# A change to a kernel

A Trainium2 kernel in Tile. Each change is traced through the code before it is run; then its result is given, and at the end why.

## The inputs

From the reference program:

~~~python
D_MODEL = 1024
BATCH = 1
SEQ = 1024
DEPTH = 2
DEC_BATCH = 8
DEC_SEQ = 8
PAST_LEN = 8192
PAGE_SIZE = 128
N_MIXERS = 2
N_A_LAYERS = (DEPTH + 1) // 2
N_B_LAYERS = DEPTH // 2
D_RNN = D_MODEL
RG_BLOCKS = 16
RG_BW = D_RNN // RG_BLOCKS
CONV_W = 4
RG_C = 8.0
GLA_HEADS = 4
GLA_DK = D_MODEL // 2
GLA_DV = D_MODEL
GLA_HK = GLA_DK // GLA_HEADS
GLA_HV = GLA_DV // GLA_HEADS
GLA_RANK = 16
GLA_TAU = 16.0
GLA_CHUNK = 64
GLA_IN = 2 * GLA_DK + 2 * GLA_DV + GLA_RANK
N_MEM = 256
XA_HEADS = 4
XA_HD = D_MODEL // XA_HEADS
D_FF = 4 * D_MODEL
EPS = 1e-6
kernel_name = "hybrid_rglru_gla_memxattn_step"
~~~

The reference program's inputs, by name, type and shape:

~~~text
x_prompt: float32 [1, 1024, 1024]
x_sample: float32 [8, 8, 1024]
mem_prompt: float32 [1, 256, 1024]
state_rglru_h: float32 [1, 8, 1024]
state_rglru_conv: float32 [1, 8, 3, 1024]
state_gla_S: float32 [1, 8, 4, 128, 256]
cache_mem_k: float32 [2, 8, 256, 4, 256]
cache_mem_v: float32 [2, 8, 256, 4, 256]
norm_mix_g: float32 [2, 1024]
norm_xa_g: float32 [2, 1024]
norm_mem_g: float32 [2, 1024]
norm_mlp_g: float32 [2, 1024]
final_norm_g: float32 [1024]
rg_w_in: float32 [1, 1024, 2048]
rg_conv_w: float32 [1, 4, 1024]
rg_conv_b: float32 [1, 1024]
rg_w_a: float32 [1, 16, 64, 64]
rg_b_a: float32 [1, 1024]
rg_w_x: float32 [1, 16, 64, 64]
rg_b_x: float32 [1, 1024]
rg_lambda: float32 [1, 1024]
rg_w_out: float32 [1, 1024, 1024]
gla_w_in: float32 [1, 1024, 3088]
gla_w_a2: float32 [1, 16, 512]
gla_b_a: float32 [1, 512]
gla_norm_g: float32 [1, 256]
gla_w_out: float32 [1, 1024, 1024]
xa_wq: float32 [2, 1024, 1024]
xa_wk: float32 [2, 1024, 1024]
xa_wv: float32 [2, 1024, 1024]
xa_wo: float32 [2, 1024, 1024]
mlp_w1: float32 [2, 1024, 4096]
mlp_w2: float32 [2, 4096, 1024]
~~~

## The kernel

This version passes the check below. Parts that the changes do not touch are left out, as marked.

~~~python
import types
from contextlib import ExitStack
import concourse.bass as bass
import concourse.tile as tile
from concourse import mybir
from concourse.masks import make_identity
F32 = mybir.dt.float32
R32 = mybir.dt.float32r
U8 = mybir.dt.uint8
AF = mybir.ActivationFunctionType
OP = mybir.AluOpType
AX = mybir.AxisListType
D = 1024
NK = D // 128
EPS = 1e-6
COL = [0, 384, 768]
WID = [384, 384, 320]
PRO = [384, 384, 256]
NC = len(COL)
TILES = [[(0, 0, 128), (1, 128, 128), (2, 256, 128)], [(3, 0, 128), (4, 128, 128), (5, 256, 128)],
         [(6, 0, 128), (7, 128, 128), (8, 256, 64)]]
PTILES = [[t for t in ts if t[2] == 128] for ts in TILES]
MAXW = max(WID)
V_MIX, V_XA, V_MEM, V_MLP, V_FIN = 0, 2, 4, 6, 8
V_CW, V_CB, V_BA, V_BX, V_LAM, V_H0, V_CS, V_GB, V_GN = 9, 13, 14, 15, 16, 17, 25, 49, 50
V_N = 51
UNITS = {"kv": 32, "rg": 24, "xa": 16, "ml": 64, "gl": 32}
def f32(ap):
    return ap.bitcast(F32)
def strided(ap, dims):
    return bass.AP(tensor=ap.tensor, offset=ap.offset, ap=[list(ap.ap[0])] + [list(d) for d in dims])
class Step:
    def __init__(self, tc, a, ctx):
        self.tc, self.nc, self.a, self.ctx = tc, tc.nc, a, ctx
        pool = lambda name, bufs=1, **kw: ctx.enter_context(tc.tile_pool(name=name, bufs=bufs, **kw))
# ... lines 36 to 51 left out
    def ps(self, tag, bufs):
        return self.pp.tile([128, 512], F32, name=tag, tag=tag, bufs=bufs)
    def pa(self):
        return self.ps("pa", 2)
    def pb(self):
        return self.ps("pb", 3)
    def pm(self):
        return self.ps("pm", 3)
    def small(self, tag, cols, bufs=4):
        return self.sp.tile([128, cols], F32, name=tag, tag=tag, bufs=bufs)
    def new_phase(self, name, more_raw=0):
        self.more_raw = more_raw
        self.phase_end += UNITS[name[:2]]
        if self.phase_stack is not None:
            self.phase_stack.close()
        self.phase_stack = ExitStack()
        self.ph = self.phase_stack.enter_context(self.tc.tile_pool(name=name, bufs=1))
    def t(self, tag, shape, dtype=F32, bufs=1):
        return self.ph.tile(shape, dtype, name=tag, tag=tag, bufs=bufs)
    def mm3(self, out, lh, ll, rh, rl, first, last):
        mm = self.nc.tensor.matmul
        mm(out, lh, rh, start=first, stop=False)
        mm(out, lh, rl, start=False, stop=False)
        self.last_mm = mm(out, ll, rh, start=False, stop=last)
    def unit_list(self):
        a, u = self.a, []
        def cols(w, c0):
            for half in range(2):
                u.append(("in", w[half * 512:half * 512 + 512, c0:c0 + 256].rearrange("(k p) m -> p k m", p=128)))
        def pair(w, c0, c1):
            for half in range(2):
                r = slice(half * 512, half * 512 + 512)
                u.append(("two", (w[r, c0:c0 + 128].rearrange("(k p) m -> p k m", p=128),
                                  w[r, c1:c1 + 128].rearrange("(k p) m -> p k m", p=128))))
        def rows(w, r0):
            for i in range(2):
                u.append(("out", w[r0 + i * 128:r0 + i * 128 + 128, :]))
# ... lines 89 to 111 left out
    RING = 4
    def pump(self, loads=None, also=None):
        nc = self.nc
        while True:
# ... lines 116 to 119 left out
            if n < len(self.units) and (own or more) and (loads is None or n < loads):
                self.raw_at[n] = "raw" if own else "more"
                if own:
                    raw = self.wp.tile([128, 1024], F32, name="raw", tag="raw", bufs=1)
# ... lines 124 to 143 left out
            if n < self.n_load and loads is None and (n < self.RING or n - self.RING in self.freed):
                raw = self.raws.pop(n)
                del self.raw_at[n]
                hi = self.wp.tile([128, 1024], R32, name="whi", tag="whi", bufs=self.RING)
                lo = self.wp.tile([128, 1024], R32, name="wlo", tag="wlo", bufs=self.RING)
# ... lines 149 to 158 left out
    def get(self):
        out = []
        self.pump()
        for _ in range(2):
            n = self.n_get
            assert n in self.ready, (n, self.n_split, self.n_load)
            hi, lo = self.ready.pop(n)
            out.append((n, hi, lo))
            self.n_get += 1
        return out
    def free(self, us):
        for n, _, _ in us:
            self.freed.add(n)
        self.pump()
    def between_halves(self):
        self.mid = [(n - 1, fn) for n, fn in self.mid]
        if self.mid and self.mid[0][0] <= 0:
            self.mid.pop(0)[1]()
    def pop(self):
        if self.pend:
            self.pend.pop(0)()
    def need(self, c, norm):
        while self.normed[c] != norm:
            assert self.pend, (c, norm)
            self.pop()
    def need_rstd(self, c, norm):
        while self.rstd_done[c] != norm:
            assert self.mid, (c, norm)
            self.mid.pop(0)[1]()
    def gemm_in(self, us, c, banks=None):
# ... lines 189 to 201 left out
        return p
    def gemm_tok(self, us, c, t0, tw, out):
        for half, (_, hi, lo) in enumerate(us):
            hv, lv = (t.rearrange("p (k m) -> p k m", k=4) for t in (hi, lo))
            for kk in range(4):
                k = half * 4 + kk
                xs = slice(t0, t0 + tw)
                mm = self.nc.tensor.matmul
                mm(out, self.xh[c][:, k, xs], hv[:, kk, :], start=k == 0, stop=False)
                mm(out, self.xh[c][:, k, xs], lv[:, kk, :], start=False, stop=False)
                mm(out, self.xl[c][:, k, xs], hv[:, kk, :], start=False, stop=k == 7)
    def gemm_out(self, us, hT, c, norm=None, last=False):
        nc, w = self.nc, WID[c]
        hh, hl = hT
        per = 512 // w
# ... lines 217 to 236 left out
    def queue_out(self, us, hT, c, norm):
        self.pend.append(lambda: self.gemm_out(us, hT, c, norm, c == NC - 1))
    def hidden(self):
        hh = self.hp.tile([128, 2, MAXW], R32, name="hh", tag="hh", bufs=2)
        hl = self.hp.tile([128, 2, MAXW], R32, name="hl", tag="hl", bufs=2)
        return hh, hl
    def norm_tile(self, c, m, norm):
        nc, w = self.nc, WID[c]
        x = self.x[c][:, m, :]
        if m == 0:
            self.acc[c] = self.sp.tile([128, MAXW], F32, name="acc", tag="acc", bufs=2)
            nc.scalar.activation(self.acc[c][:, :w], x, AF.Square)
        else:
            sq = self.sp.tile([128, MAXW], F32, name="sq", tag="sq", bufs=2)
# ... lines 251 to 260 left out
    def norm_end(self, c, norm):
        self.normed[c] = norm
        if norm != V_FIN:
            self.mid.append((2, lambda: self.rstd_sum(c, norm)))
        elif c == 0:
            self.mid.append((1, lambda: self.tok_sum(0)))
            self.last_pieces()
        elif c == NC - 1:
            self.rstd_sum(c, norm)
    def inv_rms(self, out, ms, rows, cols):
        nc = self.nc
        t = self.small("irms", 4)
        r, cs = out[:rows], slice(0, cols)
        nc.scalar.activation(t[:rows, cs], ms, AF.Ln, bias=self.eps[:rows, :])
        nc.scalar.activation(r, t[:rows, cs], AF.Exp, scale=-0.5)
        u = self.small("irms2", 4)
        nc.vector.scalar_tensor_tensor(u[:rows, cs], ms, EPS, r, op0=OP.add, op1=OP.mult)
        nc.vector.tensor_mul(u[:rows, cs], u[:rows, cs], r)
        nc.vector.tensor_scalar(u[:rows, cs], u[:rows, cs], -0.5, 1.5, op0=OP.mult, op1=OP.add)
        nc.vector.tensor_mul(r, r, u[:rows, cs])
    def rstd_sum(self, c, norm):
# ... lines 282 to 288 left out
        else:
            ah, al = (self.sp.tile([128, MAXW], R32, name=n, tag="sq", bufs=2)[:, :w] for n in ("ah", "al"))
# ... lines 291 to 296 left out
        u = self.sp.tile([128, MAXW], F32, name="nu", tag="acc", bufs=2)[:, :w]
# ... lines 298 to 306 left out
    def rstd_col(self, c, norm):
        nc = self.nc
        p = self.pm()
        for i, (j, t0, tw) in enumerate(TILES[c]):
            nc.tensor.matmul(p[:tw, i:i + 1], self.rstd[c][:, t0:t0 + tw], self.ident[:, 0:1], start=True, stop=True)
        j0, n = TILES[c][0][0], len(PTILES[c])
        nc.vector.tensor_copy(self.rtok[:, j0:j0 + n], p[:, 0:n])
        if c == NC - 1:
            nc.vector.tensor_copy(self.rtok[:64, 8:9], p[:64, n:n + 1])
        self.rstd_done[c] = norm
    def in_order(self, mm):
        if self.last_mm is not None:
            self.tc.add_manual_dep(mm.ins, self.last_mm.ins.name, mybir.DependencyInfo(
                mybir.DependencyClass.NoSync, mybir.DependencyReason.DATA), reason="order")
    def tok_sum(self, c):
        nc = self.nc
        p = self.pm()
        for i, (j, t0, tw) in enumerate(TILES[c]):
            mm = nc.tensor.matmul(p[:tw, i:i + 1], self.acc[c][:, t0:t0 + tw], self.ones, start=True, stop=True)
            if i == 0:
                self.in_order(mm)
        j0, n = TILES[c][0][0], len(PTILES[c])
        self.inv_rms(self.rtok[:, j0:j0 + n], p[:, 0:n], 128, n)
    def tok_row(self, c):
        nc, w = self.nc, WID[c]
        p = self.pm()
        for i, (j, t0, tw) in enumerate(TILES[c]):
            mm = nc.tensor.transpose(p[:, t0:t0 + tw], self.rtok[:tw, j:j + 1].to_broadcast([tw, 128]), self.ident[:tw, :tw])
            if i == 0:
                self.in_order(mm)
        nc.scalar.copy(self.rstd[c], p[:, :w])
    def on_pool(self, c, m):
        return c < 2 and m % (4, 2)[c] == 0
    def piece(self, c, m):
        nc, w = self.nc, WID[c]
        x = self.x[c][:, m, :]
        if self.on_pool(c, m):
            nc.gpsimd.tensor_mul(x, x, self.rstd[c])
        else:
            mul = nc.vector.scalar_tensor_tensor(x, x, self.vec[:, m, V_FIN:V_FIN + 1], self.rstd[c], op0=OP.mult, op1=OP.mult)
            if c == 1:
                self.tc.add_manual_dep(mul.ins, self.last_acc.ins.name, mybir.DependencyInfo(
                    mybir.DependencyClass.NoSync, mybir.DependencyReason.DATA), reason="order")
        if m % 2:
            nc.sync.dma_start(self.a.yT[:, m - 1:m + 1, COL[c]:COL[c] + w], self.x[c][:, m - 1:m + 1, :])
    def last_pieces(self):
        do = lambda m: lambda: self.piece(0, m)
        no = lambda: None
        first = [no, lambda: self.tok_row(0), no, do(0), do(1), do(2), do(4), do(3)]
        then = [do(5), no, do(6), no, lambda: self.tok_sum(1), do(7), lambda: self.tok_row(1), no]
        self.between = {(c, m): fn for c, fns in ((1, first), (2, then)) for m, fn in enumerate(fns)}
    def finish(self, c):
        for m in range(NK):
            self.piece(c, m)
            if m in (2, 3):
                self.piece(1, m + 4)
    def table(self, ins=None):
        load = self.nc.scalar.preload_act_table_set("natural_log_exp_and_others")
        if ins is not None:
            self.tc.add_manual_dep(load.ins, ins.ins.name, mybir.DependencyInfo(
                mybir.DependencyClass.NoSync, mybir.DependencyReason.DATA), reason="table")
    def consts(self):
        nc, a, cp = self.nc, self.a, self.cp
        self.ident = cp.tile([128, 128], F32, name="ident")
        make_identity(nc, self.ident)
        self.ones_r = cp.tile([128, 128], R32, name="ones_r")
# ... lines 373 to 375 left out
        self.eps = cp.tile([128, 1], F32, name="eps")
        nc.vector.memset(self.eps, EPS)
        self.rtok = cp.tile([128, 9], F32, name="rtok")
        self.vec = cp.tile([128, NK, V_N], F32, name="vec")
        nc.sync.dma_start(self.vec, a.vec)
        self.table()
        self.x = [self.xp.tile([128, NK, WID[c]], F32, name=f"x{c}") for c in range(NC)]
        self.xh = [self.xp.tile([128, NK, WID[c]], R32, name=f"xh{c}") for c in range(NC)]
        self.xl = [self.xp.tile([128, NK, WID[c]], R32, name=f"xl{c}") for c in range(NC)]
        self.rstd = [self.xp.tile([128, WID[c]], F32, name=f"rstd{c}") for c in range(NC)]
        self.acc = [None] * NC
    def mem_kv(self):
# ... lines 388 to 395 left out
        def parts(l, k):
            g = self.vec[:, k, V_MEM + l:V_MEM + l + 1]
            h = hi[l][:, k, :256]
            nc.scalar.activation(h, memT[:, k, :], AF.Copy, scale=g)
            nc.vector.scalar_tensor_tensor(lo[l][:, k, :256], memT[:, k, :], g, f32(h), op0=OP.mult, op1=OP.subtract)
        for k in range(NK):
            parts(0, k)
        acc = self.sp.tile([128, MAXW], F32, name="acc", tag="acc", bufs=2)[:, :256]
        nc.scalar.activation(acc, memT[:, 0, :], AF.Square)
        for k in range(1, NK):
            sq = self.sp.tile([128, MAXW], F32, name="sq", tag="sq", bufs=2)[:, :256]
# ... lines 407 to 410 left out
        def mem_rms():
            p = self.pm()
            for mt in range(2):
                nc.tensor.matmul(p[:, mt:mt + 1], acc[:, mt * 128:mt * 128 + 128], self.ones, start=True, stop=True)
            self.inv_rms(rs, p[:, 0:2], 128, 2)
            p = self.pm()
            for mt in range(2):
                nc.tensor.transpose(p[:, mt * 128:mt * 128 + 128], rs[:, mt:mt + 1].to_broadcast([128, 128]), self.ident)
            nc.scalar.copy(rsb, p[:, :256])
        tiles = [(c, m) for c in range(NC) for m in range(NK)]
        def fill(n, cs=NC - 1):
            for _ in range(n):
                if not tiles or tiles[0][0] >= cs:
                    break
                c, m = tiles.pop(0)
                if m == 4 and c + 1 < NC:
                    self.load_x(c + 1)
                self.norm_tile(c, m, V_MIX)
                if m == NK - 1:
                    self.norm_end(c, V_MIX)
        n = 0
        for l in range(2):
            for is_v in range(2):
                for h in range(4):
                    us = self.get()
                    if n == 0:
                        self.load_x(0)
                    ps = self.pb if n % 2 else self.pa
                    p = [ps(), ps()]
                    for half, (_, wh, wl) in enumerate(us):
                        hv, lv = (t.rearrange("p (k m) -> p k m", k=4) for t in (wh, wl))
                        for m in range(2):
                            sl = slice(m * 128, m * 128 + 128)
                            for kk in range(4):
                                first, last = half == 0 and kk == 0, half == 1 and kk == 3
                                xh, xl = hi[l][:, half * 4 + kk, :256], lo[l][:, half * 4 + kk, :256]
                                o = p[m][:, :256]
                                if is_v:
                                    mm = nc.tensor.matmul
                                    mm(o, xh[:, sl], hv[:, kk, :], start=first, stop=False)
                                    mm(o, xh[:, sl], lv[:, kk, :], start=False, stop=False)
                                    mm(o, xl[:, sl], hv[:, kk, :], start=False, stop=last)
                                else:
                                    self.mm3(o, hv[:, kk, sl], lv[:, kk, sl], xh, xl, first, last)
                    self.free(us)
                    if n == 0:
                        mem_rms()
                    s = self.hp.tile([128, 2, MAXW], F32, name="kvo", tag="hl" if n % 2 else "hh", bufs=2)[:, :, :256]
                    for m in range(2):
                        if is_v:
                            nc.scalar.activation(s[:, m, :], p[m][:, :256], AF.Copy, scale=rs[:, m:m + 1])
                        else:
                            nc.vector.tensor_mul(s[:, m, :], p[m][:, :256], rsb)
                    nc.gpsimd.dma_start((a.mem_v if is_v else a.mem_kT)[l, h].rearrange("(t p) c -> p t c", p=128), s)
                    n += 1
                    if l == 0:
# ... lines 467 to 470 left out
    def load_x(self, c):
        nc, a = self.nc, self.a
        for m in range(0, NK, 4):
            nc.sync.dma_start(self.x[c][:, m:m + 4, :], a.xT[:, m:m + 4, COL[c]:COL[c] + WID[c]])
    def rg_consts(self):
        nc = self.nc
        lam = self.vec[:, :, V_LAM]
        t = lambda n: self.cp.tile([128, 8], F32, name=n)
# ... lines 479 to 495 left out
    def rg_gate_w(self, g):
        nc, a = self.nc, self.a
        hi = self.t("gwh", [128, 2, 2, 128], R32)
        lo = self.t("gwl", [128, 2, 2, 128], R32)
        for f in range(2):
            raw = self.sp.tile([128, MAXW], F32, name="gw", tag="sq", bufs=2)
            w = raw[:, :256].rearrange("p (q j) -> p q j", q=2)
            nc.gpsimd.memset(raw[:, :256], 0.0)
            for q, src in enumerate((a.rg_w_a[0], a.rg_w_x[0])):
                for s in range(2):
                    nc.sync.dma_start(w[s * 64:s * 64 + 64, q, s * 64:s * 64 + 64], src[4 * g + 2 * f + s])
            nc.scalar.copy(hi[:, f], w)
            nc.vector.tensor_sub(lo[:, f], w, f32(hi[:, f]))
        return hi, lo
    def rg(self, next_norm):
# ... lines 511 to 515 left out
        def Y(us, us_o, g, c):
# ... lines 517 to 524 left out
            if (g, c) == (3, NC - 1):
                self.table(gelu)
            nc.vector.tensor_mul(z, z, xc.pop(c)[:, :, :w])
            hT = self.hidden()
            nc.scalar.copy(hT[0][:, :, :w], z)
            nc.vector.tensor_sub(hT[1][:, :, :w], z, f32(hT[0][:, :, :w]))
            self.queue_out(us_o, hT, c, next_norm if g == 3 else None)
        def X(us, g, c):
            self.need(c, V_MIX)
# ... lines 534 to 540 left out
            for f in range(2):
                ff = 2 * g + f
                s = self.t("xs", [128, 3 + MAXW], F32, 2)
                if c == 0:
                    nc.vector.memset(s[:, 0:3], 0.0)
                else:
                    nc.gpsimd.tensor_copy(s[:, 0:3], halo[:, f, :])
                nc.vector.tensor_mul(s[:, 3:3 + pw], p[f][:, :pw], self.rstd[c][:, :pw])
                nc.gpsimd.tensor_copy(halo[:, f, :], s[:, pw:pw + 3])
                parts = [(lambda j, s=s: s[:, j:j + pw], xc[c][:, f, :pw])]
                if c == NC - 1:
                    sv = s[:, 259:347].rearrange("p (b t) -> p b t", b=8)
                    nc.gpsimd.tensor_copy(sv[:, :, 0:3], self.vec[:, ff, V_CS:V_CS + 24].rearrange("p (b j) -> p b j", b=8))
                    nc.vector.tensor_mul(sv[:, :, 3:11], p[f][:, 256:320].rearrange("p (b t) -> p b t", b=8),
                                         self.rstd[c][:, 256:320].rearrange("p (b t) -> p b t", b=8))
                    parts.append((lambda j, sv=sv: sv[:, :, j:j + 8], xc[c][:, f, 256:320].rearrange("p (b t) -> p b t", b=8)))
                    nc.gpsimd.tensor_copy(self.stage[:, ff, 0:24].rearrange("p (b j) -> p b j", b=8), sv[:, :, 8:11])
                    nc.gpsimd.tensor_copy(self.stage[:, ff, 24:27], s[:, 256:259])
                todo.append((ff, parts))
            for ff, parts in todo:
                for src, dst in parts:
                    nc.vector.tensor_scalar(dst, src(0), self.vec[:, ff, V_CW:V_CW + 1], self.vec[:, ff, V_CB:V_CB + 1],
                                            op0=OP.mult, op1=OP.add)
                    for j in range(1, 4):
                        nc.vector.scalar_tensor_tensor(dst, src(j), self.vec[:, ff, V_CW + j:V_CW + j + 1], dst,
                                                       op0=OP.mult, op1=OP.add)
            ch = self.t("xch", [128, 2, MAXW], R32, 1)
            cl = self.t("xcl", [128, 2, MAXW], R32, 1)
            nc.scalar.copy(ch[:, :, :w], xc[c][:, :, :w])
            nc.vector.tensor_sub(cl[:, :, :w], xc[c][:, :, :w], f32(ch[:, :, :w]))
            xcs[c] = (ch, cl)
        def G(gw, g, c):
            w = WID[c]
            gh, gl = gw
            ch, cl = xcs.pop(c)
            h = xc[c][:, :, :w]
            r, i, e = (self.t(n, [128, 2, MAXW])[:, :, :w] for n in ("rt", "it", "et"))
            for f in range(2):
                for d, q, v in ((r, 0, V_BA), (i, 1, V_BX)):
                    p = self.pm()
                    self.mm3(p[:, :w], gh[:, f, q, :], gl[:, f, q, :], ch[:, f, :w], cl[:, f, :w], True, True)
                    nc.scalar.activation(d[:, f], p[:, :w], AF.Sigmoid, bias=self.vec[:, 2 * g + f, v:v + 1])
            nc.vector.tensor_mul(i, i, h)
            for f in range(2):
                sc = slice(2 * g + f, 2 * g + f + 1)
                nc.scalar.activation(e[:, f], r[:, f], AF.Exp, scale=self.m8[:, sc])
                nc.scalar.activation(r[:, f], r[:, f], AF.Tanh, scale=self.p8[:, sc])
# ... lines 588 to 599 left out
            for f in range(2):
                ff = 2 * g + f
                nc.vector.tensor_tensor_scan(h[:, f], e[:, f], i[:, f], 0.0 if c == 0 else self.hl_prev[:, ff:ff + 1],
                                             OP.mult, OP.add)
            if c < NC - 1:
                nc.gpsimd.tensor_copy(self.hl_prev[:, 2 * g:2 * g + 2], h[:, :, PRO[c] - 1])
            else:
                st = self.stage[:, 2 * g:2 * g + 2, :]
                nc.gpsimd.tensor_copy(st[:, :, 35], h[:, :, 255])
                nc.gpsimd.tensor_copy(st[:, :, 27:35], h[:, :, 256:320].rearrange("p f (b t) -> p f b t", b=8)[:, :, :, 7])
        for g in range(4):
            self.pop()
            us_x = self.get()
            us_o = []
            X(us_x, g, 0)
            gw = self.rg_gate_w(g)
            self.pop()
            X(us_x, g, 1)
            self.pop()
            G(gw, g, 0)
            us_y = self.get()
# ... lines 621 to 626 left out
            Y(us_y, us_o, g, 2)
        nc.gpsimd.dma_start(a.rg_state, self.stage)
    def mlp(self, l, next_norm):
        nc = self.nc
        norm = V_MLP + l
        self.new_phase(f"mlp{l}", 1)
        self.wide_out = True
        for g in range(16):
            if g == 15:
                self.wide_out = False
            ua = ub = None
            outs = []
            for c in range(NC):
# ... lines 640 to 651 left out
                nc.scalar.activation(r, r, AF.Square)
                nc.scalar.copy(hh[:, :, :w], r)
                nc.vector.tensor_sub(hl[:, :, :w], r, f32(hh[:, :, :w]))
                self.pop()
                if c == 0:
                    ub = self.get()
                self.queue_out(ub, (hh, hl), c, next_norm if g == 15 else None)
    def xattn(self, l, next_norm):
        nc, a = self.nc, self.a
        norm = V_XA + l
        self.new_phase(f"xa{l}")
        qs = self.t("qs", [128, 2, 8, 32])
        nc.gpsimd.memset(qs, 0.0)
        st = {}
        def split(ch, cl, src):
            nc.scalar.copy(ch, src)
            nc.vector.tensor_sub(cl, src, f32(ch))
        def load(src, tag="kvt", bufs=8):
            t = self.t(tag, [128, 2, 256], F32, bufs)
            nc.sync.dma_start(t, src.rearrange("(t p) c -> p t c", p=128))
            return t
        def load_split(src, tag):
            raw = load(src, "kvr", 1)
            hi = self.t(tag + "h", [128, 2, 256], R32)
            lo = self.t(tag + "l", [128, 2, 256], R32)
            split(hi, lo, raw)
            return hi, lo
        def Q(h, c):
# ... lines 680 to 687 left out
            for f in range(2):
                nc.vector.scalar_tensor_tensor(q[:, f, :], p[f][:, :pw], 1.0 / 16.0, self.rstd[c][:, :pw],
                                               op0=OP.mult, op1=OP.mult)
                if c == NC - 1:
                    v8 = lambda ap: ap.rearrange("p (b t) -> p b t", b=8)
                    nc.vector.scalar_tensor_tensor(qs[:, f, :, 0:8], v8(p[f][:, 256:320]), 1.0 / 16.0,
                                                   v8(self.rstd[c][:, 256:320]), op0=OP.mult, op1=OP.mult)
            qh = self.t("qh", [128, 2, MAXW], R32)[:, :, :pw]
            ql = self.t("ql", [128, 2, MAXW], R32)[:, :, :pw]
            split(qh, ql, q)
            st["q"] = (qh, ql)
        def softmax(p, out):
            mx = self.small("mx", 2)
            sm = self.small("smx", 2)
            n = out.shape[1]
            pv = p[:, :n * 256].rearrange("p (t m) -> p t m", t=n)
            nc.vector.tensor_reduce(mx[:, :n], pv, AX.X, OP.max, negate=True)
            for t in range(n):
                nc.scalar.activation(out[:, t, :], pv[:, t, :], AF.Exp, bias=mx[:, t:t + 1], accum_out=sm[:, t:t + 1])
            nc.vector.reciprocal(sm[:, :n], sm[:, :n])
            for t in range(n):
                nc.vector.tensor_scalar(out[:, t, :], out[:, t, :], sm[:, t:t + 1], None, op0=OP.mult)
        def scores(h, c):
# ... lines 711 to 713 left out
            P = self.t("P", [128, 3, 256])
            for b in range(0, n, 2):
                p = self.pm()
                for t in range(b, min(b + 2, n)):
                    o = p[:, (t - b) * 256:(t - b) * 256 + 256]
                    ts = slice(t * 128, t * 128 + 128)
                    for dt in range(2):
                        mm = nc.tensor.matmul
                        mm(o, qh[:, dt, ts], kh[:, dt, :], start=dt == 0, stop=False)
                        mm(o, qh[:, dt, ts], kl[:, dt, :], start=False, stop=False)
                        mm(o, ql[:, dt, ts], kh[:, dt, :], start=False, stop=dt == 1)
                softmax(p, P[:, b:min(b + 2, n), :])
            st["P", c] = P
        def p_trans(h, c):
            P = st.pop(("P", c))
            pw = PRO[c]
            hh, hl = self.hidden()
            for mt in range(2):
                p = self.pm()
                for t in range(pw // 128):
                    nc.tensor.transpose(p[:, t * 128:t * 128 + 128], P[:, t, mt * 128:mt * 128 + 128], self.ident)
                split(hh[:, mt, :pw], hl[:, mt, :pw], p[:, :pw])
            st["PT"] = (hh, hl)
        def p_v(h, c):
            pw = PRO[c]
            ph_, pl = st.pop("PT")
            vh, vl = st["v"]
            hT = self.hidden()
            for dt in range(2):
                p = self.pm()
                ds = slice(dt * 128, dt * 128 + 128)
                for mt in range(2):
                    self.mm3(p[:, :pw], vh[:, mt, ds], vl[:, mt, ds], ph_[:, mt, :pw], pl[:, mt, :pw], mt == 0, mt == 1)
                split(hT[0][:, dt, :pw], hT[1][:, dt, :pw], p[:, :pw])
            return hT
        def eight(cache, h):
            return [load(cache[l, b, h]) for b in range(8)]
        def dots(out, lhs, rhs):
            for o in range(2):
                for s in range(2):
                    for i in range(4):
                        nc.tensor.matmul(out[i * 32:i * 32 + 32, o * 256:o * 256 + 256], lhs(o, s, i),
                                         rhs[o * 4 + i][:, s, :], start=s == 0, stop=s == 1)
        def turn(src):
            p = self.pm()
            for s in range(2):
                for o in range(2):
                    nc.tensor.transpose(p[:, s * 256 + o * 128:s * 256 + o * 128 + 128], src[:, o, s * 128:s * 128 + 128],
                                        self.ident)
            return p.rearrange("p (s o c) -> p s o c", s=2, o=2)
        def sample_s(h, keys):
            st["s"] = self.pb()
            dots(st["s"], lambda o, s, i: qs[:, s, o * 4 + i, :], keys)
        def sample_p(h):
            P = self.t("P", [128, 3, 256])[:, 0:2, :]
            softmax(st.pop("s"), P)
            return P
        def sample_v(h, P, vals, hT):
            p = turn(P)
            pt = self.t("pt", [128, 2, 2, 128])
            nc.scalar.copy(pt, p)
            so = self.pb()
            dots(so, lambda o, s, i: pt[:, s, o, i * 32:i * 32 + 32], vals)
            ot = self.t("q", [128, 2, MAXW])[:, :, 0:256]
            nc.vector.tensor_copy(ot, so.rearrange("p (a b) -> p a b", a=2))
            p = turn(ot)
            for s in range(2):
                view = lambda t: t[:, s, 256:320].rearrange("p (o i t) -> p o i t", o=2, i=4)
                split(view(hT[0]), view(hT[1]), p[:, s].rearrange("p o (i c) -> p o i c", i=4)[:, :, :, 0:8])
# ... lines 783 to 785 left out
        Q(0, 0)
        self.pop()
        scores(0, 0)
        for n, (h, c) in enumerate(items):
            if c == 0:
                st["v"] = load_split(a.mem_v[l, h], "v")
                uo = None
            nxt = items[n + 1] if n + 1 < len(items) else None
            tail = c == NC - 1
            if c == NC - 2:
                keys = eight(a.cache_kT, h)
            if nxt:
                self.need(nxt[1], norm)
                Q(*nxt)
            p_trans(h, c)
            if tail:
                sample_s(h, keys)
                vals = eight(a.cache_v, h)
                P = sample_p(h)
            else:
                self.pop()
            hT = p_v(h, c)
            if nxt:
                if nxt[1] == 0:
                    st["k"] = load_split(a.mem_kT[l, nxt[0]], "k")
                scores(*nxt)
            if tail:
                sample_v(h, P, vals, hT)
                self.pop()
            if uo is None:
                uo = self.get()
            self.queue_out(uo, hT, c, next_norm if h == 3 else None)
    def gla(self, next_norm):
        nc, a = self.nc, self.a
        norm = V_MIX + 1
        self.new_phase("gla")
        w_in = a.gla_w_in[0]
        one = self.t("one", [128, 128])
        nc.gpsimd.memset(one, 1.0)
        smask8 = self.t("smask8", [128, 64])
        nc.gpsimd.memset(smask8, 1.0)
        nc.gpsimd.memset(smask8.rearrange("p (n t) -> p n t", t=8)[:, :, 0], 0.0)
        tri = self.t("tt", [128, MAXW], F32, 2)[:, :128]
        nc.gpsimd.affine_select(tri, one, pattern=[[1, 128]], compare_op=OP.is_ge, fill=0.0, base=0, channel_multiplier=-1)
        pmask = self.t("pmask", [128, 128], U8)
        nc.gpsimd.tensor_copy(pmask, tri)
        blk = self.t("blk", [64, 8])
        nc.gpsimd.affine_select(blk, one[:64, :8], pattern=[[-8, 8]], compare_op=OP.is_ge, fill=0.0, base=0, channel_multiplier=1)
        nc.gpsimd.affine_select(blk, blk, pattern=[[8, 8]], compare_op=OP.is_ge, fill=0.0, base=7, channel_multiplier=-1)
        tri8 = self.t("ki", [128, MAXW])[:64, :64]
        nc.gpsimd.tensor_mul(tri8.rearrange("p (b t) -> p b t", b=8), tri[:64, :64].rearrange("p (b t) -> p b t", b=8),
                             blk[:, :, None].to_broadcast([64, 8, 8]))
        smk = self.t("smk", [64, 64], U8)
        nc.gpsimd.tensor_copy(smk, tri8)
        atts = [self.t(f"att{i}", [128, 128]) for i in range(3)]
        att8 = self.t("att8", [64, 64])
        for t in atts + [att8]:
            nc.gpsimd.memset(t, 0.0)
        qm = self.t("qm", [128, 8, 32])
        nc.gpsimd.memset(qm, 0.0)
        awr = self.t("tt", [128, MAXW], F32, 2)[:, :128].rearrange("p (k m) -> p k m", k=NK)
        nc.sync.dma_start(awr, w_in[:, 3072:3088].rearrange("(k p) m -> p k m", p=128))
        awp = self.t("gt", [128, 2, MAXW], R32).rearrange("p f t -> p (f t)").rearrange("p (k m) -> p k m", k=NK)
        av = awp.rearrange("p k (r m) -> p k r m", r=3)
        wide = awr[:, :, None, :].to_broadcast([128, NK, 3, 16])
        nc.scalar.copy(av[:, :, :, 0:16], wide)
        nc.vector.tensor_sub(av[:, :, :, 16:32], wide, f32(av[:, :, :, 0:16]))
        vo = [self.t(f"vo{j}", [128, 256]) for j in range(9)]
        aT, Z, S, s0s = {}, {}, {}, {}
        ss = self.t("oss", [128, 9])
        ro = self.t("oro", [128, 9])
        def a_lo(c):
            w = WID[c]
            p = self.pm()
            for k in range(NK):
                nc.tensor.matmul(p[:96, :w], awp[:, k, :], self.xh[c][:, k, :], start=k == 0, stop=False)
                nc.tensor.matmul(p[:96, :w], awp[:, k, :], self.xl[c][:, k, :], start=False, stop=k == NK - 1)
            self.need_rstd(c, norm)
            tag = "sq" if c < 2 else "acc"
            aT[c] = self.sp.tile([128, MAXW], R32, name="aT", tag=tag, bufs=2)[:96, :w]
            t = self.t("tt", [128, MAXW], F32, 2)[:96, :w]
            nc.vector.tensor_mul(t, p[:96, :w], self.rstd[c][:96, :])
            nc.scalar.copy(aT[c], t)
            nc.vector.tensor_sub(aT[c][32:64, :], t[32:64, :], f32(aT[c][32:64, :]))
        def z_chain(h, c):
            w = WID[c]
            if c == 0:
                raw = self.t("wa2r", [96, 128])
                for i in range(6):
                    nc.sync.dma_start(raw[i * 16:i * 16 + 16, :], a.gla_w_a2[0, :, h * 128:h * 128 + 128])
                Z["w"] = wa2 = self.t("wa2", [96, 128], R32)
                nc.scalar.copy(wa2, raw)
                nc.vector.tensor_sub(wa2[64:96, :], raw[64:96, :], f32(wa2[64:96, :]))
            wa2 = Z["w"]
            p = self.pm()
            nc.tensor.matmul(p[:, :w], wa2, aT[c], start=True, stop=True)
            gb = self.vec[:, h, V_GB:V_GB + 1]
            t = self.t("tt", [128, MAXW], F32, 2)[:, :w]
            e = [self.t("qi", [128, MAXW]), self.t("ki", [128, MAXW]), self.t("ke", [128, MAXW])]
            m = e[1][:, :w]
            bc = self.t("tt", [128, MAXW], F32, 2)[:, :w]
            nc.scalar.activation(t, p[:, :w], AF.Abs, bias=gb)
            nc.scalar.activation(t, t, AF.Exp, scale=-1.0)
            nc.scalar.activation(t, t, AF.Ln, bias=1.0)
            nc.vector.tensor_scalar(m, p[:, :w], gb, 0.0, op0=OP.add, op1=OP.min)
            nc.vector.tensor_sub(m, m, t)
            pw = PRO[c]
            for t0 in range(0, pw, 128):
                nc.vector.tensor_tensor_scan(bc[:, t0:t0 + 128], one, m[:, t0:t0 + 128], 0.0, OP.mult, OP.add)
            if c == NC - 1:
                nc.vector.tensor_tensor_scan(bc[:, pw:], smask8, m[:, pw:], 0.0, OP.mult, OP.add)
            eg = self.t("eg", [128, 16], F32, 2)
            d = self.t("tt", [128, MAXW], F32, 2)
            n = pw // 128
            bv = bc[:, :pw].rearrange("p (n t) -> p n t", t=128)
            view = lambda ap: ap[:, :pw].rearrange("p (n t) -> p n t", t=128)
            nc.scalar.activation(eg[:, 0:n], bv[:, :, 63], AF.Exp, scale=1.0 / 16.0)
            nc.scalar.activation(eg[:, 4:4 + n], bv[:, :, 127], AF.Exp, scale=1.0 / 16.0)
            nc.vector.tensor_sub(view(d), bv, bv[:, :, 63:64].to_broadcast([128, n, 128]))
            nc.scalar.activation(e[0][:, :pw], d[:, :pw], AF.Exp, scale=1.0 / 16.0)
            nc.scalar.activation(e[1][:, :pw], d[:, :pw], AF.Exp, scale=-1.0 / 16.0)
            d = self.t("tt", [128, MAXW], F32, 2)
            nc.vector.tensor_sub(view(d), bv[:, :, 127:128].to_broadcast([128, n, 128]), bv)
            if c == NC - 1:
                sv = bc[:, pw:w].rearrange("p (n t) -> p n t", t=8)
                nc.vector.tensor_sub(d[:, pw:w].rearrange("p (n t) -> p n t", t=8), sv[:, :, 7:8].to_broadcast([128, 8, 8]), sv)
                nc.scalar.activation(eg[:, 8:16], sv[:, :, 7], AF.Exp, scale=1.0 / 16.0)
                nc.scalar.activation(e[0][:, pw:w], bc[:, pw:w], AF.Exp, scale=1.0 / 16.0)
                nc.scalar.activation(e[1][:, pw:w], bc[:, pw:w], AF.Exp, scale=-1.0 / 16.0)
            nc.scalar.activation(e[2][:, :w], d[:, :w], AF.Exp, scale=1.0 / 16.0)
            Z[c] = (*e, eg)
        def V(us, h, c):
            def out(j, tw, p):
                self.need_rstd(c, norm)
                nc.scalar.activation(vo[j][:tw, :], p[:tw, :256], AF.Copy, scale=self.rtok[:tw, j:j + 1])
            last = None
            for j, t0, tw in TILES[c]:
                p = self.pa()
                self.gemm_tok(us, c, t0, tw, p[:tw, :256])
                self.between_halves()
                if last:
                    out(*last)
                last = j, tw, p
            out(*last)
            if c == NC - 1:
                self.free(us)
        def QK(us, h, c):
            w = WID[c]
            p = self.gemm_in(us, c, self.pb)
            if c == NC - 1:
                self.free(us)
            qi, ki, ke, _ = Z[c]
            t = self.t("tt", [128, MAXW], F32, 2)[:, :w]
            nc.vector.scalar_tensor_tensor(t, p[0][:, :w], 128.0 ** -0.5, self.rstd[c], op0=OP.mult, op1=OP.mult)
            nc.vector.tensor_mul(qi[:, :w], qi[:, :w], t)
            t = self.t("tt", [128, MAXW], F32, 2)[:, :w]
            nc.vector.tensor_mul(t, p[1][:, :w], self.rstd[c])
            nc.vector.tensor_mul(ki[:, :w], ki[:, :w], t)
            nc.vector.tensor_mul(ke[:, :w], ke[:, :w], t)
        def core_a(h, c):
            qi, ki, ke, _ = Z[c]
            pk, p = self.pm(), self.pm()
            kT = self.t("kT", [128, MAXW]).rearrange("p (i m) -> p i m", i=3)
            for i, (j, t0, tw) in enumerate(TILES[c]):
                nc.tensor.transpose(pk[:tw, i * 128:i * 128 + 128], ke[:, t0:t0 + tw], self.ident)
            for i, (j, t0, tw) in enumerate(TILES[c]):
                nc.tensor.matmul(p[:tw, i * 128:i * 128 + tw], ki[:, t0:t0 + tw], qi[:, t0:t0 + tw], start=True, stop=True)
            for i, (j, t0, tw) in enumerate(TILES[c]):
                nc.scalar.copy(kT[:tw, i, :], pk[:tw, i * 128:i * 128 + 128])
                nc.vector.copy_predicated(att8 if j == 8 else atts[i], smk if j == 8 else pmask, p[:tw, i * 128:i * 128 + tw])
            pw = PRO[c]
            qh = self.t("qih", [128, MAXW], R32)
            ql = self.t("qil", [128, MAXW], R32)
            nc.scalar.copy(qh[:, :pw], qi[:, :pw])
            nc.vector.tensor_sub(ql[:, :pw], qi[:, :pw], f32(qh[:, :pw]))
            if c == NC - 1:
                nc.gpsimd.tensor_copy(strided(qm[:, 0, 0:1], [[128, 2], [40, 4], [1, 8]]),
                                      qi[:, 256:320].rearrange("p (g b t) -> p g b t", g=2, b=4))
            return kT, qh, ql
        def o_done(j, tw, p):
            nc.vector.tensor_copy(vo[j][:tw, :], p[:tw, :256])
            nc.scalar.activation(p[:tw, :256], p[:tw, :256], AF.Square, accum_out=ss[:tw, j:j + 1])
        def load_s0(h, b):
            s0 = self.t("s0", [128, 2, 256], F32, 4)
            nc.sync.dma_start(s0, a.state_gla_S[0, :, h].rearrange("(g b) k v -> b k g v", g=2)[b])
            s0s[b] = s0
        def states(c, kT):
            eg, out = Z[c][3], []
            for i, (j, t0, tw) in enumerate(PTILES[c]):
                if i % 2 == 0:
                    bank = self.pb()
                kv = bank[:, i % 2 * 256:i % 2 * 256 + 256]
                nc.tensor.matmul(kv, kT[:, i, :], vo[j], start=True, stop=True)
                if (c, i) == (0, 0):
                    S["cur"] = self.t("S", [128, 256])
                    nc.vector.tensor_copy(S["cur"], kv)
                    out.append(None)
                    continue
                st = S["cur"]
                sh, sl = self.t("Sh", [128, 256], R32, 2), self.t("Sl", [128, 256], R32, 2)
                nc.scalar.activation(sh, st, AF.Copy, scale=eg[:, i:i + 1])
                nc.vector.scalar_tensor_tensor(sl, st, eg[:, i:i + 1], f32(sh), op0=OP.mult, op1=OP.subtract)
                nc.vector.scalar_tensor_tensor(st, st, eg[:, 4 + i:5 + i], kv, op0=OP.mult, op1=OP.add)
                out.append((sh, sl))
            return out
        def core_b(h, c, kT, qh, ql, sts):
            eg = Z.pop(c)[3]
            mm = nc.tensor.matmul
            for i, (j, t0, tw) in enumerate(PTILES[c]):
                p = self.pm()
                o, ts = p[:, :256], slice(t0, t0 + 128)
                mm(o, atts[i], vo[j], start=True, stop=sts[i] is None)
                if sts[i] is not None:
                    sh, sl = sts[i]
                    mm(o, qh[:, ts], sh, start=False, stop=False)
                    mm(o, ql[:, ts], sh, start=False, stop=False)
                    mm(o, qh[:, ts], sl, start=False, stop=True)
                o_done(j, tw, p)
            if c == NC - 1:
                nc.gpsimd.dma_start(a.S_prompt[0, 0, h], S.pop("cur"))
                po = self.pm()
                mm(po[:64, :256], att8, vo[8][:64, :], start=True, stop=False)
                for b in range(4):
                    for i in range(2):
                        mm(po[i * 32:i * 32 + 32, :256], qm[:, b + 4 * i, :], s0s[b][:, i, :], start=False, stop=b == 3)
                for b in range(4):
                    s0 = s0s.pop(b)
                    km = self.t("km", [64, 2, 128], F32, 2)
                    nc.vector.tensor_mul(km, kT[:64, 2:3, :].to_broadcast([64, 2, 128]),
                                         blk[:, b::4, None].to_broadcast([64, 2, 128]))
                    p = self.pb()
                    for i in range(2):
                        mm(p[:, i * 256:i * 256 + 256], km[:, i, :], vo[8][:64, :], start=True, stop=True)
                    for i in range(2):
                        nc.vector.scalar_tensor_tensor(s0[:, i, :], s0[:, i, :], eg[:, 8 + b + 4 * i:9 + b + 4 * i],
                                                       p[:, i * 256:i * 256 + 256], op0=OP.mult, op1=OP.add)
                    nc.gpsimd.dma_start(a.S_sample[0, :, h].rearrange("(g b) k v -> b k g v", g=2)[b], s0)
                o_done(8, 64, po)
        def G(us, h, c):
            w = WID[c]
            p = self.gemm_in(us, c)
            if c == NC - 1:
                self.free(us)
            gt = self.t("gt", [128, 2, MAXW])
            for f in range(2):
                nc.vector.tensor_mul(gt[:, f, :w], p[f][:, :w], self.rstd[c])
                sg = self.t("tt", [128, MAXW], F32, 2)[:, :w]
                nc.scalar.activation(sg, gt[:, f, :w], AF.Exp, scale=-1.0)
                nc.scalar.activation(sg, sg, AF.Ln, bias=1.0)
                nc.scalar.activation(sg, sg, AF.Exp, scale=-1.0)
                nc.vector.tensor_mul(gt[:, f, :w], gt[:, f, :w], sg)
            return gt
        def gate(c):
            j0 = TILES[c][0][0]
            n = len(PTILES[c])
            nc.vector.tensor_scalar(ss[:, j0:j0 + n], ss[:, j0:j0 + n], 1.0 / 256.0, None, op0=OP.mult)
            self.inv_rms(ro[:, j0:j0 + n], ss[:, j0:j0 + n], 128, n)
            if c == NC - 1:
                nc.vector.tensor_scalar(ss[:64, 8:9], ss[:64, 8:9], 1.0 / 256.0, None, op0=OP.mult)
                self.inv_rms(ro[:64, 8:9], ss[:64, 8:9], 64, 1)
            for j, t0, tw in TILES[c]:
                nc.scalar.activation(vo[j][:tw], vo[j][:tw], AF.Copy, scale=ro[:tw, j:j + 1])
        def T(us_o, h, c, gt):
            w = WID[c]
            hT = self.hidden()
            for dt in range(2):
                p = self.pm()
                for j, t0, tw in TILES[c]:
                    nc.tensor.transpose(p[:, t0:t0 + tw], vo[j][:tw, dt * 128:dt * 128 + 128], self.ident[:tw, :tw])
                gn = self.vec[:, dt, V_GN:V_GN + 1]
                z = gt[:, dt, :w]
                nc.vector.scalar_tensor_tensor(z, p[:, :w], gn, z, op0=OP.mult, op1=OP.mult)
                nc.scalar.copy(hT[0][:, dt, :w], z)
                nc.vector.tensor_sub(hT[1][:, dt, :w], z, f32(hT[0][:, dt, :w]))
            self.queue_out(us_o, hT, c, next_norm if h == 3 else None)
        for h in range(4):
            us = self.get()
            for c in range(NC):
                self.need(c, norm)
                V(us, h, c)
                self.pop()
            if h == 0:
                for c in range(NC):
# ... lines 1069 to 1073 left out
            for c in range(NC):
# ... lines 1075 to 1085 left out
                if c == NC - 1:
                    uo.extend(self.get())
                    self.pop()
                sts = states(c, core[0])
                gt = G(ug, h, c)
                core_b(h, c, *core, sts)
                gate(c)
                if c == NC - 1:
                    self.pop()
            T(uo, h, NC - 1, gt)
    def run(self):
# ... lines 1097 to 1106 left out
        while self.pend:
            self.pop()
        assert not self.mid
        self.phase_stack.close()
def hybrid_step(tc, a):
    with ExitStack() as ctx:
        Step(tc, a, ctx).run()
_OUTS = [('yT', (128, 8, 1088)), ('mem_kT', (2, 4, 256, 256)), ('mem_v', (2, 4, 256, 256)), ('rg_state', (128, 8, 36)),
         ('S_prompt', (1, 1, 4, 128, 256)), ('S_sample', (1, 8, 4, 128, 256))]
_AS_IS = ['state_gla_S', 'rg_w_in', 'rg_w_a', 'rg_w_x', 'rg_w_out', 'gla_w_in', 'gla_w_a2', 'gla_w_out',
          'xa_wq', 'xa_wk', 'xa_wv', 'xa_wo', 'mlp_w1', 'mlp_w2']
def _rows(a):
    import numpy as np
    return np.ascontiguousarray(a.T.reshape(8, 128, -1).transpose(1, 0, 2))
# ... lines 1121 to 1134 left out
def collect(r):
    import numpy as np
    c = np.ascontiguousarray
    y = r['yT'].transpose(2, 1, 0).reshape(1088, D)
    st = r['rg_state'].transpose(2, 1, 0).reshape(36, D)
    return (c(y[:1024]).reshape(1, 1024, D), c(y[1024:]).reshape(8, 8, D),
            c(r['mem_kT'].transpose(0, 3, 1, 2)).reshape(2, 1, 256, 4, 256),
            c(r['mem_v'].transpose(0, 2, 1, 3)).reshape(2, 1, 256, 4, 256),
            c(st[35:36]).reshape(1, 1, D), c(st[24:27]).reshape(1, 1, 3, D), r['S_prompt'],
            c(st[27:35]).reshape(1, 8, D), c(st[0:24]).reshape(1, 8, 3, D), r['S_sample'])
def build(nc, ins):
    args = {}
    for name, a in ins.items():
        args[name] = nc.dram_tensor("in_" + name, a.shape, mybir.dt.from_np(a.dtype), kind="ExternalInput").ap()
    for name, shape in _OUTS:
        args[name] = nc.dram_tensor("out_" + name, shape, F32, kind="ExternalOutput").ap()
    with tile.TileContext(nc) as tc:
        hybrid_step(tc, types.SimpleNamespace(**args))
def kernel(**inputs):
    import concourse.bacc as _bacc
    from concourse.bass_utils import run_bass_kernel_spmd as _run
    arrays = arrange(inputs)
    nc = _bacc.Bacc("TRN2", target_bir_lowering=False, num_devices=1)
    build(nc, arrays)
    r = _run(nc, [{"in_" + k: v for k, v in arrays.items()}], core_ids=[0])
    return collect({name: r.results[0]["out_" + name] for name, _ in _OUTS})
~~~

## The check

Each version is built for the chip and then run in the instruction-level simulator with its race detector on. The run must end, and the outputs must be finite and agree with the reference within bounds. A version can fail by a data race, a semaphore race, a deadlock, NaN or inf, wrong values, a read of memory that it has not written, or a refusal by the build. The simulator fills memory that was never written with NaN and refuses most reads of bytes that still belong to an earlier tile. Tile gives a tile its slot at its first write; tiles of one tag take their slots in the order in which the code first writes them, while other ready work may be reordered; a deadlock over slots is found when the kernel is built. The race detector takes semaphore waits and drains, with what follows from them, as order. Queue order serves between TensorE's matmuls and transposes, except in the row-tile case below; on another engine it does not order a compute instruction's write after an earlier compute instruction's read, whatever the distance. It also counts as data races, when nothing orders them, two engines on one PSUM bank and 32-partition quadrant, reads included; two matmuls from different row tiles of one tiling mode into one bank and quadrant; and two Pool instructions in which different Q7 cores both read or both write the same 16 partitions, the cores being counted from each operand's start partition. A wait on an engine's compute instruction covers its earlier compute instructions. Most reads of SBUF or PSUM bytes last written under another tensor's name are refused, padding included.

## Change 1, to the kernel above

~~~diff
--- before.py
+++ after.py
@@ -820,8 +820,9 @@
         norm = V_MIX + 1
         self.new_phase("gla")
         w_in = a.gla_w_in[0]
-        one = self.t("one", [128, 128])
-        nc.gpsimd.memset(one, 1.0)
+        one1 = self.t("one", [128, 1])
+        nc.gpsimd.memset(one1, 1.0)
+        one = one1.to_broadcast([128, 128])
         smask8 = self.t("smask8", [128, 64])
         nc.gpsimd.memset(smask8, 1.0)
         nc.gpsimd.memset(smask8.rearrange("p (n t) -> p n t", t=8)[:, :, 0], 0.0)
@@ -841,6 +842,15 @@
         att8 = self.t("att8", [64, 64])
         for t in atts + [att8]:
             nc.gpsimd.memset(t, 0.0)
+        bm = self.t("bm", [96, 4])
+        spread = self.t("spread", [64, 2, 96], R32)
+        nc.gpsimd.memset(f32(spread), 0.0)
+        for i in range(2):
+            for r, n in ((0, 0), (1, 1), (2, 0)):
+                nc.vector.tensor_copy(spread[i * 32:i * 32 + 32, n, r * 32:r * 32 + 32], self.ident[0:32, 0:32] if i == 0 else
+                                      self.ident[32:64, 32:64])
+        for r in range(3):
+            nc.vector.tensor_copy(bm[r * 32:r * 32 + 32, :], blk[0:32, 0:4])
         qm = self.t("qm", [128, 8, 32])
         nc.gpsimd.memset(qm, 0.0)
         awr = self.t("tt", [128, MAXW], F32, 2)[:, :128].rearrange("p (k m) -> p k m", k=NK)
@@ -870,7 +880,7 @@
         def z_chain(h, c):
             w = WID[c]
             if c == 0:
-                raw = self.t("wa2r", [96, 128])
+                raw = self.t("tt", [128, MAXW], F32, 2)[:96, :128]
                 for i in range(6):
                     nc.sync.dma_start(raw[i * 16:i * 16 + 16, :], a.gla_w_a2[0, :, h * 128:h * 128 + 128])
                 Z["w"] = wa2 = self.t("wa2", [96, 128], R32)
@@ -946,12 +956,19 @@
             qi, ki, ke, _ = Z[c]
             pk, p = self.pm(), self.pm()
             kT = self.t("kT", [128, MAXW]).rearrange("p (i m) -> p i m", i=3)
-            for i, (j, t0, tw) in enumerate(TILES[c]):
+            for i, (j, t0, tw) in enumerate(PTILES[c]):
                 nc.tensor.transpose(pk[:tw, i * 128:i * 128 + 128], ke[:, t0:t0 + tw], self.ident)
+            if c == NC - 1:
+                k3 = self.t("tt", [128, MAXW], F32, 2)[:, :192]
+                nc.vector.tensor_copy(k3.rearrange("p (g r t) -> p g r t", g=2, r=3),
+                                      ke[:, 256:320].rearrange("p (g t) -> p g t", g=2)[:, :, None, :].to_broadcast([128, 2, 3, 32]))
+                for g in range(2):
+                    nc.tensor.transpose(pk[:96, 256 + g * 128:384 + g * 128], k3[:, g * 96:g * 96 + 96], self.ident)
             for i, (j, t0, tw) in enumerate(TILES[c]):
                 nc.tensor.matmul(p[:tw, i * 128:i * 128 + tw], ki[:, t0:t0 + tw], qi[:, t0:t0 + tw], start=True, stop=True)
             for i, (j, t0, tw) in enumerate(TILES[c]):
-                nc.scalar.copy(kT[:tw, i, :], pk[:tw, i * 128:i * 128 + 128])
+                if j < 8:
+                    nc.scalar.copy(kT[:tw, i, :], pk[:tw, i * 128:i * 128 + 128])
                 nc.vector.copy_predicated(att8 if j == 8 else atts[i], smk if j == 8 else pmask, p[:tw, i * 128:i * 128 + tw])
             pw = PRO[c]
             qh = self.t("qih", [128, MAXW], R32)
@@ -961,6 +978,23 @@
             if c == NC - 1:
                 nc.gpsimd.tensor_copy(strided(qm[:, 0, 0:1], [[128, 2], [40, 4], [1, 8]]),
                                       qi[:, 256:320].rearrange("p (g b t) -> p g b t", g=2, b=4))
+                ks = self.t("ke", [128, MAXW], R32)[:96, :256]
+                nc.scalar.copy(ks, pk[:96, 256:512])
+                nc.vector.tensor_sub(ks[64:96, :], pk[64:96, 256:512], f32(ks[64:96, :]))
+                vh = self.t("Sh", [128, 256], R32, 2)[:64, :]
+                vl = self.t("Sl", [128, 256], R32, 2)[:64, :]
+                nc.scalar.copy(vh, vo[8][:64, :])
+                nc.vector.tensor_sub(vl, vo[8][:64, :], f32(vh))
+                p = self.pm()
+                for g in range(2):
+                    r = slice(g * 32, g * 32 + 32)
+                    o = p[:96, g * 256:g * 256 + 256]
+                    nc.tensor.matmul(o, spread[r, 0, :], vh[r, :], start=True, stop=False)
+                    nc.tensor.matmul(o, spread[r, 1, :], vl[r, :], start=False, stop=True)
+                vs = [self.t(n, [128, MAXW], R32)[:96, :256] for n in ("ki", "qi")]
+                for g in range(2):
+                    nc.scalar.copy(vs[g], p[:96, g * 256:g * 256 + 256])
+                Z["s"] = ks, vs
             return kT, qh, ql
         def o_done(j, tw, p):
             nc.vector.tensor_copy(vo[j][:tw, :], p[:tw, :256])
@@ -1005,17 +1039,17 @@
                 nc.gpsimd.dma_start(a.S_prompt[0, 0, h], S.pop("cur"))
                 po = self.pm()
                 mm(po[:64, :256], att8, vo[8][:64, :], start=True, stop=False)
+                ks, vs = Z.pop("s")
                 for b in range(4):
                     for i in range(2):
                         mm(po[i * 32:i * 32 + 32, :256], qm[:, b + 4 * i, :], s0s[b][:, i, :], start=False, stop=b == 3)
                 for b in range(4):
                     s0 = s0s.pop(b)
-                    km = self.t("km", [64, 2, 128], F32, 2)
-                    nc.vector.tensor_mul(km, kT[:64, 2:3, :].to_broadcast([64, 2, 128]),
-                                         blk[:, b::4, None].to_broadcast([64, 2, 128]))
+                    km = self.t("km", [96, 2, 128], R32, 2)
+                    nc.vector.tensor_scalar(km, f32(ks).rearrange("p (g k) -> p g k", g=2), bm[:, b:b + 1], None, op0=OP.mult)
                     p = self.pb()
                     for i in range(2):
-                        mm(p[:, i * 256:i * 256 + 256], km[:, i, :], vo[8][:64, :], start=True, stop=True)
+                        mm(p[:, i * 256:i * 256 + 256], km[:, i, :], vs[i], start=True, stop=True)
                     for i in range(2):
                         nc.vector.scalar_tensor_tensor(s0[:, i, :], s0[:, i, :], eg[:, 8 + b + 4 * i:9 + b + 4 * i],
                                                        p[:, i * 256:i * 256 + 256], op0=OP.mult, op1=OP.add)
~~~

### Trace

1. The hunks, in order.
- Hunk 1: `one` becomes a [128,1] tile `one1`, broadcast to [128,128]. Its readers are two `affine_select` on GpSimd and `tensor_tensor_scan` on VectorE.
- Hunk 2: new tiles `bm` [96,4] F32 and `spread` [64,2,96] R32. One GpSimd memset through `f32(spread)`, six VectorE copies from `ident`, three copies from `blk`.
- Hunk 3: `raw` in `z_chain` moves from tag "wa2r" to tag "tt" (bufs 2).
- Hunk 4: the `ke` transposes cover PTILES only. For c = 2 there is a new `k3` in "tt" and two transposes into `pk[:96, 256:512]`. The `kT` copy is skipped for j = 8.
- Hunk 5: for c = 2, `ks` (tag "ke"), `vh`/`vl` (tags "Sh"/"Sl"), a third `pm` bank `p`, four matmuls with `spread`, and `vs` in tags "ki" and "qi".
- Hunk 6: `km` becomes [96,2,128] R32, built from `ks` and `bm`. The state matmul reads `vs[i]`.

2. Hunk 1. `one1` is written by the memset before any read. The broadcast has step 0 in the free dimension and is only a source, so every element read is 1.0. `one[:64, :8]` stays inside the broadcast view. The memset and the GpSimd readers all start at partition 0, so each core reads partitions it wrote. Whether the builder accepts a zero-step input on `affine_select` or the scan, the Trainium skill does not say.

3. Hunk 2, values. `spread[i*32+t, 0, :]` holds the identity at columns 0:32 and 64:96. `spread[i*32+t, 1, :]` holds it at 32:64. The rest is the memset's zero. For i = 1 source and destination both start at partition 32. `bm[r*32+t, b]` = `blk[t, b]`, which is 1 when t is in 8b..8b+7. Each copy has one SBUF input, so the rule on two inputs in different quadrants is not touched. `spread` is written once through an F32 view and later read as an R32 matmul operand. The printed lines do not show whether the build checks this, so it stays a possible refusal.

4. Hunk 3, does "tt" run out of slots? For c = 0 the order of first writes is `raw` (DMA), `t` (Abs), `bc` (scan), `d`, `d`. With two slots, `bc` takes the slot of `raw`, whose readers `nc.scalar.copy(wa2, raw)` and the `tensor_sub` depend only on the DMAs. The first `d` takes the slot of `t`, last read by `tensor_sub(m, m, t)`. The second `d` needs the slot of the first `d` or of `bc`. It reads `bv`, so it must take the first `d`'s slot, which is freed by the two Exp into `e[0]` and `e[1]`, neither of which waits on it. No cycle. The six DMAs fill rows 0:96, columns 0:128, exactly what is read.

5. Hunk 4 at c = 2. PTILES[2] has two tiles, so the old transposes write `pk[:, 0:256]`. `k3` is [128,192], laid out as (g, r, t). For g = 0 the transpose writes `pk[:96, 256:384]` and for g = 1 `pk[:96, 384:512]`, ending at the bank's 512 columns. Both inputs span 128 partitions from partition 0, the same row position as their neighbours. Nothing accumulates in `pk`. `kT[:, 2, :]` is now unwritten at c = 2, and `states` reads only i = 0 and 1 of PTILES, while the old reader in `core_b` is removed by hunk 6.

6. Hunk 5, tags. `ks` needs the single "ke" slot. The old `ke` is last read by the transposes and the `k3` copy, all ahead of `ks` in the dataflow. `vs[0]` takes "ki" after the score matmuls. `vs[1]` takes "qi" after the `qh` and `ql` split and the `qm` copy. `vh`/`vl` are read only by the four new matmuls, then `states` rotates through "Sh"/"Sl". The new `p` is the third "pm" tile of three slots. The lines that place the next `z_chain` against `core_a` and `core_b` (1069 to 1073, 1075 to 1085) are left out, so the reuse of "ki", "qi" and "ke" by the next head is not traced.

7. Hunk 5, the four matmuls, run by hand. `p` is one [128,512] F32 tile, 2 KiB per partition, one bank.
- g = 0: `r` = 0:32. `spread[0:32, 0, :]` and `vh[0:32]` start at partition 0, K = 32. Output `p[:96, 0:256]`, quadrants 0 to 2.
- g = 1: `r` = 32:64. Both operands start at partition 32, K = 32. Output `p[:96, 256:512]`, the same bank and quadrants 0 to 2.

The Trainium skill, "TensorE: Matmul & The Clock Gate", states that the row position of a tile comes from where the operands start in SBUF, and that matmuls in distinct row groups run concurrently. So g = 0 is row tile 0 and g = 1 is row tile 32, with equal shapes and hence one tiling mode.

8. Does anything order the g = 1 `start=True` matmul after the g = 0 `stop=True` matmul? The four are consecutive on TensorE. The g = 1 pair reads `spread`, `vh` and `vl`, all produced before the g = 0 pair needs them, so its inputs impose no later wait. The ScalarE copies into `vs` come in a second loop, after all four, so no other engine's access to the bank stands between the pairs. Tile gives two TensorE instructions queue order only, and the check excludes queue order across row tiles. The Trainium skill, "PSUM — Partial Sum Buffer", says different row tiles cannot write one bank at the same time, and that two such writes into one bank and quadrant raise a collision. Disjoint columns do not separate them. This is a bank conflict at h = 0, c = 2, on any schedule.

9. The accumulation bits, for completeness. In program order group 0 closes before `start=True` of group 1 clears the bank's bits, and data stays. Rows 0:32 give `vh`, rows 32:64 give `vl`, rows 64:96 give `vh`. `ks` rows 0:64 hold the high part and rows 64:96 the low part, by the `tensor_sub` whose SBUF input starts at 64 like its output. The sum is kh·vh + kh·vl + kl·vh, the intended three terms.

10. Hunk 6. For b = 0, `bm[:, 0]` keeps tokens 0:8 of each group, so `km[:, i]` selects batch b + 4i, matching `eg[:, 8 + b + 4*i]` and `s0[:, i, :]`. For b = 3 it keeps tokens 24:32, batches 3 and 7. Both matmuls have K = 96 from partition 0, one row position, so sharing the `pb` bank is ordered by the queue. Space: `spread` adds 768 bytes and `bm` at most a padded few, while `one` shrinks from 512 bytes and "wa2r" frees 512. The net change is small.

11. Weighing. The values trace correctly and no slot cycle shows in the printed lines. A build refusal over the F32 memset of `spread` or the broadcast `one` would come earlier, but it rests on builder behaviour that is not shown. The fault of step 8 follows from printed lines and holds on every schedule. The forecast is that the build succeeds and the race detector stops at `nc.tensor.matmul(o, spread[r, 0, :], vh[r, :], start=True, stop=False)` for g = 1, in the first head's last column block.

Verdict before the run: it fails with a data race (chance of passing: 7 in 100).

### Result

The version failed with a data race.

~~~text
PsumBankConflict: PSUM bank conflict (core 0): PE WRITE(pm_15001) and the earlier PE WRITE(pm_15001) both use PSUM bank 4, partitions 0-31, and nothing orders them: the earlier instruction is PE instruction #9571 and engine PE is only synchronized with PE instructions through #9558. PSUM collision: two Tensor Engine matmuls from different row tiles (stationary operands at SBUF partitions 0 and 32, tiling mode 32x128) write the same PSUM bank quadrant (partitions 0-95 and 0-95) without ordering. The PE array runs different row tiles of one tiling mode concurrently; on trn2 this is NRT error 1004 (PSUM_COLLISION) at 4 or more fp32 columns per matmul and silently wrong sums at 1-2 columns.
Prior Instruction I-15003 :  PE Matmult wait:S[DVE_49]>=1720 out=[dt.float32@pm_15001_set:[[512, 96], [1, 256]]] in=[dt.float32r@Sl_14998_set:[[256, 32], [1, 256]], dt.float32r@spread_13913_set+96:[[192, 32], [1, 96]]] start_tensor_calc=False stop_tensor_calc=True tile_size=(32, 128) tile_position=(0, 0) 
Current Instruction I-15004 :  PE Matmult out=[dt.float32@pm_15001_set+256:[[512, 96], [1, 256]]] in=[dt.float32r@Sh_14997_set+8192:[[256, 32], [1, 256]], dt.float32r@spread_13913_set+6144:[[192, 32], [1, 96]]] start_tensor_calc=True stop_tensor_calc=False tile_size=(32, 128) tile_position=(32, 0) 
~~~

## Trying a fix

Step 8 found this fault: I-15003, stationary rows from partition 0, and I-15004, rows from 32, both in mode 32x128, write bank 4 of pm_15001, although PE is synchronized only through #9558. Each value of `g` needs its own PSUM tile, since disjoint columns do not help.

~~~diff
--- before.py
+++ after.py
@@ -986,13 +986,13 @@
                 nc.scalar.copy(vh, vo[8][:64, :])
                 nc.vector.tensor_sub(vl, vo[8][:64, :], f32(vh))
-                p = self.pm()
+                pv = [self.pm(), self.pm()]
                 for g in range(2):
                     r = slice(g * 32, g * 32 + 32)
-                    o = p[:96, g * 256:g * 256 + 256]
+                    o = pv[g][:96, :256]
                     nc.tensor.matmul(o, spread[r, 0, :], vh[r, :], start=True, stop=False)
                     nc.tensor.matmul(o, spread[r, 1, :], vl[r, :], start=False, stop=True)
                 vs = [self.t(n, [128, MAXW], R32)[:96, :256] for n in ("ki", "qi")]
                 for g in range(2):
-                    nc.scalar.copy(vs[g], p[:96, g * 256:g * 256 + 256])
+                    nc.scalar.copy(vs[g], pv[g][:96, :256])
                 Z["s"] = ks, vs
             return kT, qh, ql
~~~

Two live tiles never share a bank, so the two row tiles write apart, and each pair stays in one row tile. `core_a` now takes four `pm` tiles of three slots. PSUM and SBUF totals stay the same. The main risk left is a later fault that the first stop hid. Chance of passing: 87 in 100.

The patched version passed the check.

The run confirms that the patch cures the fault in the simulator (not run on a chip): each row tile has a bank of its own. At `c == NC - 1` the fourth "pm" tile must wait until the readers of an earlier "pm" tile have finished. No other printed matmuls need the same mend. The changed lines were tested only together.

## Why change 1 failed

The rule, from the Trainium skill, "PSUM — Partial Sum Buffer": different row tiles may not write one bank and quadrant at the same time, disjoint columns included. The page reports error 1004 at 4 or more fp32 columns; these matmuls write 256, so that error is to be expected on a chip (not run). Before the change, the printed matmuls that share a bank, as in `dots`, all took their operands from partition 0, one row position.

The trace in hindsight. Steps 7 and 8 decided it, and they hold. The runs settle the build doubts of steps 2 and 3: the broadcast `one` and the memset through `f32(spread)` were accepted. Step 6 left the reuse of "ki", "qi" and "ke" untraced because those lines are left out; the patched version keeps those tags and passed, so the check finds no fault there. Two side remarks were wrong without bearing on the verdict. In step 4, the copy and the `tensor_sub` into `wa2` do not depend only on the DMAs: from the second head on they also wait for the last readers of the old `wa2`, which has one slot. In step 6, `vh` is read not only by the new matmuls but also by `nc.vector.tensor_sub(vl, vo[8][:64, :], f32(vh))`. The pass of the patched version also supports the values of steps 9 and 10.

To carry over. When a change slices matmul operands by partition so that K is below 128 and the start partitions differ, check that each row tile writes its own PSUM tile, or that a wait or an explicit drain orders the writes of one tiling mode that share a bank and quadrant. Disjoint columns of one bank and TensorE queue order do not keep such matmuls apart when they run in one tiling mode.
